# A change to a kernel

A Trainium2 kernel in raw Bass. Each change is traced through the code before it is run; then its result is given, and at the end why.

## The inputs

From the reference program:

~~~python
D_MODEL = 1024
BATCH = 1
SEQ = 256
DEPTH = 2
CHUNK = 64
N_A = DEPTH // 2
N_B = DEPTH - N_A
N_DENSE = (DEPTH + 1) // 2
N_MOE = DEPTH // 2
GMLP_CHUNK = 128
A_FFN = 6 * D_MODEL
A_HALF = A_FFN // 2
A_GROUPS = 8
A_GROUP_DIM = A_HALF // A_GROUPS
B_HEAD_DIM = 64
B_HEADS = D_MODEL // B_HEAD_DIM
Q_BLOCK = 128
D_FF = ((8 * D_MODEL // 3 + 255) // 256) * 256
N_EXPERTS = 8
TOP_K = 2
D_EXPERT = 7 * D_MODEL // 2
RMS_EPS = 1e-6
NEG_INF = -1e30
HEAD_DIM = 64
ROT_DIM = HEAD_DIM // 4
ROPE_THETA = 500000.0
DIL_GROUPS = ((128, 1), (512, 4), (2048, 16))
HEADS_PER_DIL_GROUP = 2
N_HEADS_A = len(DIL_GROUPS) * HEADS_PER_DIL_GROUP
N_HEADS_B = 6
N_HEADS_M = 4
MOBA_BLOCK = 256
MOBA_TOPK = 3
MOBA_Q_CHUNK = 32
N_MEM = 256
D_FF_2 = 4 * D_MODEL
N_BRANCH = 3
WIDTH_A = N_HEADS_A * HEAD_DIM
WIDTH_A_OUT = HEADS_PER_DIL_GROUP * HEAD_DIM
WIDTH_B = N_HEADS_B * HEAD_DIM
WIDTH_M = N_HEADS_M * HEAD_DIM
D_IN = 3 * WIDTH_A + 3 * WIDTH_B + WIDTH_M + N_BRANCH * D_MODEL
def setup_inputs(seed=0):
    out = dict(first_inputs(seed))
    for name, value in second_inputs(seed + 1).items():
        if name != "x":
            out[name + "_2"] = value
    return out
def setup_inputs(seed=0):
    import zlib
    import numpy as np
    out = dict(_drawn_inputs(seed))
    spreads = {}
    factors = {'a_v_norm_g': 3.173,
     'kv_norm_g': 8.0,
     'kv_b_f': 3.658,
     'k_norm_g': 3.925,
     'b_norm_g': 4.478,
     'q_norm_g': 8.0,
     'norm_mix_2': 3.945,
     'norm_mem_2': 8.0}
    for name, (base, spread) in spreads.items():
        noise = np.random.default_rng([zlib.crc32(name.encode()), seed]).standard_normal(out[name].shape)
        drawn = base * np.exp(spread * noise) if base else spread * noise
        out[name] = jnp.asarray(drawn.astype(out[name].dtype))
    for name, factor in factors.items():
        out[name] = (out[name] * factor).astype(out[name].dtype)
    return out
~~~

## The kernel

This version passes the check below. Parts that the changes do not touch are left out, as marked.

~~~python
import itertools
from contextlib import ExitStack
import concourse.bass as bass
from concourse import mybir
F32 = mybir.dt.float32
F32R = mybir.dt.float32r
BF16 = mybir.dt.bfloat16
I32 = mybir.dt.int32
U32 = mybir.dt.uint32
ALU = mybir.AluOpType
ACT = mybir.ActivationFunctionType
AX = mybir.AxisListType
P = 128
S = 256
NT = S // P
D = 1024
KC = D // P
BANK = 512
# ... lines 19 to 27 left out
HEADS = D // HD
N_EXP = 8
D_EXP = 3584
NS = D_EXP // BANK
SLOTS = P
# ... lines 33 to 103 left out
    last = [None, None]
# ... lines 105 to 124 left out
LATE = {k: n for n, k in enumerate(["A", "F", "KV", "M", "X", "Mem", "U"])}
XRS = {k: n for n, k in enumerate(["O0", "Y0", "Y"])}
H_STAGE = {k: n for n, k in enumerate(["A", "F", "B", "X", "U"])}
# ... lines 128 to 134 left out
    return keys + [("dn", N_STEP - 1, i) for i in range(2)]
EXPERT = expert_units()
N_EU = len(EXPERT)
EU = {k: n for n, k in enumerate(EXPERT)}
assert N_EU % RING == 0 and N_EU % E_RAW == 0
E_SCAT = 4
FILLS = [(), (), (), (0,), (1,), (2, 3), ()]
CAUSAL, NEAR, D4, D4OFF, D16, D16OFF = range(N_MASK)
def items_first():
    out = []
    for t in range(NT):
# ... lines 146 to 183 left out
BESIDE1 = [[0, 1], [2], [3], [4], [6], [5], [7]]
AHEAD1 = [("bi", 2, 0), ("bi", 2, 1), ("bi", 2, 1), ("bi", 2, 1), ("bi", 3, 0), None, None]
# ... lines 186 to 192 stand in the diff
            return ctx.enter_context(nc.sbuf_tensor(name, shape, dt))
        def sem(name):
            return ctx.enter_context(nc.semaphore(name))
        def two_views(name, shape):
            offset = (nc.sbuf_base + 31) // 32 * 32
            rounded = sb(name + "_r", shape, F32R)
            return nc.alloc_sbuf_tensor_at(name, shape, F32, offset=offset), rounded
        raw = sb("raw", [P, RING, UNIT])
        w_hi = sb("w_hi", [P, RING, UNIT], F32R)
        w_lo = sb("w_lo", [P, RING, UNIT], F32R)
        h = sb("h", [P, NT, D])
# ... lines 204 to 210 left out
        arena = sb("arena", [P, 6 * NT * D])
        qz, qzr = two_views("qz", [P, HEADS, S])
        kT, kTr = two_views("kT", [P, KC, S])
        cst = sb("cst", [P, N_CST])
        sml = sb("sml", [P, N_SML])
        identb = sb("identb", [P, P], BF16)
        maskb = sb("maskb", [P, N_MASK, P], BF16)
        wf2 = sb("wf2", [P, KC, 2 * HEADS], F32R)
        wr2 = wf2[:, :, 0:2 * N_EXP]
        ss = sb("ss", [P, NT])
        var = sb("var", [P, 2 * HEADS])
        sd = sb("sd", [P, 2 * HEADS])
        rs = sb("rs", [P, 2 * HEADS])
        rsn = sb("rsn", [P, len(LATE), NT])
        ssv = sb("ssv", [P, NT, NA])
        nmx = sb("nmx", [P, 2, 8])
# ... lines 227 to 232 stand in the diff
        iota8 = cst[:, C_IOTA:C_IOTA + N_EXP]
        ones = cst[:, C_ONES:C_ONES + P]
        ones2 = cst[:, C_ONES:C_ONES + S]
        mask_f = gu[:, :, :].rearrange("p t n -> p (t n)")[:, 0:N_MASK * P]
        def slab(n, width=NT * D, at=0):
            return arena[:, n * NT * D + at:n * NT * D + at + width]
        v_a = slab(0, NT * A_HALF).rearrange("p (t n) -> p t n", t=NT)
        gv_b = slab(3, A_HALF)
        wsT = slab(4, A_GROUPS * P, at=D).rearrange("p (g i) -> p g i", g=A_GROUPS)
        ws = slab(5, A_GROUPS * P).rearrange("p (g j) -> p g j", g=A_GROUPS)
        wsr = slab(5).rearrange("p (t g i) -> p t g i", t=NT, g=A_GROUPS)
        k_t = slab(0).rearrange("p (t n) -> p t n", t=NT)
# ... lines 245 to 259 left out
        ye_hi = qzr[:, 5:9, :].rearrange("p k n -> p (k n)")
        ye_lo = qzr[:, 9:13, :].rearrange("p k n -> p (k n)")
        hg = slab(0).rearrange("p (t d) -> p t d", t=NT)
        gm_b = slab(1, D)
        lg = slab(1, NT * 8, at=D).rearrange("p (t n) -> p t n", t=NT)
        mx8 = slab(1, NT * 8, at=D + 16).rearrange("p (t n) -> p t n", t=NT)
        mi8 = slab(1, NT * 8, at=D + 32).bitcast(U32).rearrange("p (t n) -> p t n", t=NT)
        mif = slab(1, NT * 8, at=D + 48).rearrange("p (t n) -> p t n", t=NT)
        gw = slab(1, NT * 4, at=D + 64).rearrange("p (t n) -> p t n", t=NT)
        one1 = slab(1, NT * 8, at=D + 80).rearrange("p (t n) -> p t n", t=NT)
        chosen = slab(1, NT * 8, at=D + 96).rearrange("p (t n) -> p t n", t=NT)
        gate1 = slab(1, NT * 8, at=D + 112).rearrange("p (t n) -> p t n", t=NT)
        gate2 = slab(1, NT * 8, at=D + 128).rearrange("p (t n) -> p t n", t=NT)
# ... lines 273 to 278 stand in the diff
        gat = slab(3, NT * 3 * D).rearrange("p (t n) -> p t n", t=NT)
        rot = pr[:, :, :].rearrange("p t n -> p (t n)")[:, 0:768].rearrange("p (f g h r) -> p f g h r", f=4, g=2, h=12)
        gfin = slab(0, D)
        Y = ctx.enter_context(nc.psum_tensor("Y", [P, 4, BANK], F32))
        U = ctx.enter_context(nc.psum_tensor("U", [P, 2, BANK], F32))
        T = ctx.enter_context(nc.psum_tensor("T", [P, 2, BANK], F32))
        logit_bank = Y[:, 0:2, :].rearrange("p a n -> p (a n)")
# ... lines 286 to 291 left out
        def branch_banks(br):
            return {0: [Y[:, 0, :], Y[:, 1, :]], 2: [U[:, 0, :], U[:, 1, :]], 1: [Y[:, 2, :], Y[:, 3, :]]}[br]
        def gathered(e):
            slot = e % 3
            if slot == 2:
                return t_hi[:, :, SLOTS:2 * SLOTS], t_lo[:, :, SLOTS:2 * SLOTS]
            tok = slice(slot * SLOTS, (slot + 1) * SLOTS)
            return x_hi[:, :, tok], x_lo[:, :, tok]
        def gather_bank(m, f):
            if m == 0 and f >= 2:
                return T[:, 3 - f, :]
# ... lines 303 to 312 stand in the diff
            return 8 * m + 2 * f + half + 1
        def expert_tokens_no(e):
# ... lines 315 to 334 left out
        hg_ready = sem("hg_ready")
# ... lines 336 to 362 left out
        h_done = sem("h_done")
# ... lines 364 to 416 left out
        r_done = sem("r_done")
# ... lines 418 to 424 left out
        e_glo = sem("e_glo")
        e_turn = sem("e_turn")
        e_comb = sem("e_comb")
        e_silu = sem("e_silu")
        e_hid = sem("e_hid")
        e_tf = sem("e_tf")
# ... lines 431 to 442 stand in the diff
        def used(key, l=None):
            n = UNITS[key] + 1
# ... lines 445 to 533 left out
        def _(sp):
# ... lines 535 to 546 left out
            sp.sem_inc(e_lo, E_RAW)
            npass = sp.alloc_register("npass")
            with sp.Fori(0, npass) as ps:
# ... lines 550 to 555 left out
                sp.wait_ge(r_done, 1)
                sp.reg_load(npass, npass_i[0:1, 0:1])
            passes = sp.value_load(npass_i[0:1, 0:1], min_val=1, max_val=2)
            units = sp.snap(passes * N_EU + (E_RAW - RING + 1))
            for l in range(DEPTH):
                for u in range(N_FIRST, N_FIRST + N_LAYER):
                    if l == 0 and u < N_FIRST + RING:
                        sp.wait_ge(e_lo, units + (u - N_FIRST))
                    if u == N_FIRST + RING:
                        sp.wait_ge(h_done, h_no("X", 1, l))
                        sp.dma_start(memr, mem.rearrange("b (t p) d -> p (b t) d", p=P)).then_inc(s_mem, 16)
                    sp.wait_ge(lo_ready, l * N_LAYER + (u + 1 - RING))
                    sp.dma_start(raw[:, unit_slot(u), :], w_layer[l, u - N_FIRST]).then_inc(loaded[unit_slot(u)], 16)
# ... lines 569 to 576 left out
        def _(pool):
# ... lines 578 to 587 left out
            pool.memset(qz[HD:HD + 1, :, :], 1.0).then_inc(s_zero, 1)
# ... lines 589 to 592 left out
            pool.dma_start(gm_b, gm_d.partition_broadcast(P)).then_inc(s_gm, 16)
            pool.wait_ge(s_gm, 16)
# ... lines 595 to 600 stand in the diff
                if l == DEPTH - 1:
                    pool.wait_ge(pv_done, item_no(N_I2 - 1, l))
                    pool.dma_start(gfin, gfin_d.partition_broadcast(P)).then_inc(s_gfin, 16)
                for t in range(NT):
                    pool.wait_ge(branch, pj_no(2, t, l))
                    pool.tensor_tensor(xr[:, t, :], gat[:, t, 0:D], gat[:, t, 2 * D:3 * D], ALU.add).then_inc(two_sums, 1)
            pool.wait_ge(s_gfin, 16)
            pool.wait_ge(h_done, h_no("X", 1, DEPTH))
            pool.tensor_tensor(gu[:, 0, :], h[:, 1, 0:BANK], gfin[:, 0:BANK], ALU.mult).then_inc(gated_half, 1)
        @block.scalar
        def _(act):
            at = [0]
            def hi(u, l=None):
# ... lines 614 to 619 left out
                act.activation(w_hi[:, s, :], raw[:, s, :], ACT.Copy).then_inc(hi_ready, 1)
# ... lines 621 to 679 left out
            def mlp_unturned(l):
                hidden(("mu", 0), ACT.Relu, "U", l)
                for c in range(1, NU):
# ... lines 683 to 695 left out
                    for p in range(2):
                        act.wait_ge(m_square, unturned(c, p, l))
                        act.activation(t_hi[:, hidden_columns(c % 2, p), :].rearrange("p k n -> p (k n)"), pr[:, p, :],
                                       ACT.Copy).then_inc(m_hi, 1)
                ahead(("md", NU - 2, 1), l)
            def split_hidden(key, chunks, l=None):
                buf = key[1] % 2
                for b in range(chunks // 2):
# ... lines 704 to 706 left out
                    act.activation(d.rearrange("p k n -> p (k n)"), T[:, T_BANK[k], :], ACT.Copy).then_inc(t_split, 1)
            def split_o0(dest, l=None):
                for g in range(2):
                    act.wait_ge(o0_scaled, half_no(g, l))
                    act.activation(dest[:, chunks_of(g, l), 0:P], turned_rows(0, g, l), ACT.Copy).then_inc(o0_hi, 1)
            def scale_o1(g, l=None):
                act.wait_ge(o1_turned, g + 1 if l is None else o1_no(l))
                c = half_of(g, l)
                act.activation(xr[:, 1, c], U[:, g, 0:c.stop - c.start], ACT.Copy).then_inc(o1_scale, 1)
            def split_o1(dest, g, l=None):
                act.wait_ge(o1_scaled, half_no(g, l))
                act.activation(dest[:, chunks_of(g, l), P:S], turned_rows(1, g, l), ACT.Copy).then_inc(o1_hi, 1)
# ... lines 719 to 738 left out
            def pT_copy(i, n, l):
                act.wait_ge(p_turned, item_no(i, l))
                act.activation(pT_sb[:, 0:n], U[:, 0, 0:n], ACT.Copy).then_inc(pT_a, 1)
# ... lines 742 to 791 left out
            def odd_heads(name, dest, g, gain):
                act.wait_ge(t_filled, filled((name, g)))
                act.activation(dest(g, 1), turned_heads(name, g, 1), ACT.Copy, scale=gain[HD:P, :]).then_inc(odd_done, 1)
# ... lines 795 to 833 left out
            for t in range(NT):
                act.wait_ge(hg_ready, t + 1)
                act.activation(xr_hi[:, t, :], hg[:, t, :], ACT.Copy, scale=late("M", t)).then_inc(xr_rounded, 1)
            act.activation(sd[:, 9:10], ones[:, 0:1], ACT.Sigmoid)
            act.wait_ge(r_diff, 1)
            act.activation(gw[:, :, 2:3], gw[:, :, 0:1], ACT.Sigmoid, scale=-1.0)
            act.activation(gw[:, :, 3:4], gw[:, :, 0:1], ACT.Sigmoid).then_inc(r_exp, 1)
            act.activation(sd[:, 10:11], ones[:, 0:1], ACT.Silu)
            act.wait_ge(unit_used, N_FIRST)
            act.sem_inc(e_used, RING)
            def gather_hi(m, f, half, n):
# ... lines 845 to 856 stand in the diff
                ld = act.snap(ps * (N_EU // E_RAW * 16))
                step0 = act.snap(ps * N_STEP)
                k = 0
                def e_hi_next():
# ... lines 861 to 864 left out
                    act.activation(w_hi[:, s, :], e_raw(k), ACT.Copy).then_inc(e_hi, 1)
# ... lines 866 to 871 left out
                for f in range(4):
                    gather_hi(0, f, 0, gath0 + (f + 1))
                def second_expert(fills):
                    for f in fills:
                        act.wait_ge(e_glo, glo0 + gathered_no(0, f, 0))
                        gather_hi(0, f, 1, gath0 + (f + 1))
                for g in range(N_STEP):
                    e, s = g // NS, g % NS
# ... lines 880 to 892 stand in the diff
                        e_ahead(EU["up", 1, 1])
                        second_expert((2,))
# ... lines 895 to 901 left out
                    act.activation(t_hi[:, 4 * (g % 2):4 * (g % 2) + 4, 0:SLOTS],
                                   T[:, g % 2, :].rearrange("p (k n) -> p k n", k=4), ACT.Copy).then_inc(e_thi, 1)
                    if g == 2:
                        second_expert((1, 0))
                    for f in FILLS[s] if e % 2 == 1 and e + 1 < N_EXP else ():
                        m = (e + 1) // 2
                        for half in range(2):
                            gather_hi(m, f, half, gath0 + (4 * m + f + 1))
                    if g == NS:
                        act.wait_ge(r_done, 1)
                        act.reg_load(npass, npass_i[0:1, 0:1])
                        passes = act.value_load(npass_i[0:1, 0:1], min_val=1, max_val=2)
                e_ahead(N_EU)
# ... lines 915 to 920 stand in the diff
            for l in range(DEPTH):
                at[0] = N_FIRST + 1 if l == 0 else at[0] - N_LAYER
# ... lines 923 to 973 left out
            for t in range(NT):
                act.wait_ge(n_var, norm_no("X") + DEPTH * 3 + t)
# ... lines 976 to 978 left out
            act.activation(xr[:, 1, 0:BANK], gu[:, 0, :], ACT.Copy, scale=rs[:, 1:2]).then_inc(out_ready, 1)
        @block.vector
        def _(dve):
            at = [0]
            steps = [0]
            def order(ins):
                steps[0] += 1
                ins.then_inc(v_step, 1)
                dve.wait_ge(v_step, steps[0])
            def lo(u, l=None):
                s = unit_slot(u)
                dve.wait_ge(hi_ready, u + 1 if l is None else l * N_LAYER + (u + 1))
                dve.tensor_tensor(w_lo[:, s, :], raw[:, s, :], w_hi[:, s, :].bitcast(F32), ALU.subtract).then_inc(lo_ready, 1)
# ... lines 992 to 1004 left out
            def row_factors(key, l=None):
                dve.tensor_scalar(var[:, 0:NT], ss[:, 0:NT], 1.0 / D, EPS, ALU.mult, ALU.add).then_inc(n_var, 1)
# ... lines 1007 to 1036 left out
            def split_o0(hi_d, lo_d, l=None):
                dve.wait_ge(o0_turned, 1 if l is None else l + 2)
                for g in range(2):
                    c = half_of(g, l)
                    dve.tensor_tensor(xr[:, 0, c], xr[:, 0, c], Y[:, g, 0:c.stop - c.start], ALU.mult).then_inc(o0_scaled, 1)
                for g in range(2):
                    dve.wait_ge(o0_hi, half_no(g, l))
                    k = chunks_of(g, l)
                    dve.tensor_tensor(lo_d[:, k, 0:P], turned_rows(0, g, l), hi_d[:, k, 0:P].bitcast(F32),
                                      ALU.subtract).then_inc(o0_done, 1)
# ... lines 1047 to 1057 left out
            def split_o1(hi_d, lo_d, g, l=None):
                dve.wait_ge(o1_hi, half_no(g, l))
                k = chunks_of(g, l)
                dve.tensor_tensor(lo_d[:, k, P:S], turned_rows(1, g, l), hi_d[:, k, P:S].bitcast(F32),
                                  ALU.subtract).then_inc(o1_done, 1)
# ... lines 1063 to 1089 left out
            def mlp_unturned(l):
# ... lines 1091 to 1095 left out
                for c in range(1, NU):
# ... lines 1097 to 1116 left out
                    for p in range(2):
                        dve.wait_ge(m_hi, unturned(c, p, l))
                        cols = hidden_columns(c % 2, p)
                        dve.tensor_tensor(t_lo[:, cols, :].rearrange("p k n -> p (k n)"), pr[:, p, :],
                                          t_hi[:, cols, :].rearrange("p k n -> p (k n)").bitcast(F32),
                                          ALU.subtract).then_inc(m_lo, 1)
                ahead(("md", NU - 2, 1), l)
            def split_hidden(key, chunks, l=None):
                buf = key[1] % 2
                for b in range(chunks // 2):
# ... lines 1127 to 1129 left out
                    dve.tensor_tensor(t_lo[:, sl, :].rearrange("p k n -> p (k n)"), T[:, T_BANK[k], :],
                                      t_hi[:, sl, :].rearrange("p k n -> p (k n)").bitcast(F32),
                                      ALU.subtract).then_inc(t_done, 1)
# ... lines 1133 to 1149 left out
            def softmax(items, beside, ready, finish, l=None):
                for i in range(-1, len(items)):
                    if i >= 0:
                        n = sum(len(o[1]) for o in items[i][1]) * P
                        dve.wait_ge(p_turned, item_no(i, l))
                        n0 = first_tiles(items[i][1]) * P
                        dve.tensor_copy(pT_sb[:, n0:n], U[:, 1, 0:n - n0]).then_inc(pT_v, 1)
                    if i + 1 < len(items):
# ... lines 1158 to 1167 left out
                        dve.tensor_reduce(most_of, logits, AX.X, ALU.max, negate=True).then_inc(mx_ready, 1)
# ... lines 1169 to 1184 left out
            for kc in range(KC):
                u, q = kc // 4, kc % 4
                dve.wait_ge(na_hi, kc + 1)
                dve.scalar_tensor_tensor(x_lo[:, kc, :], T[:, kc % 2, q // 2 * S:(q // 2 + 1) * S],
                                         sml[:, G_A + kc:G_A + kc + 1], x_hi[:, kc, :].bitcast(F32),
                                         ALU.mult, ALU.subtract).then_inc(na_lo if q < 2 else t_done, 1)
                dve.wait_ge(*((part_hi, 3 * u + q + 1) if q < 3 else (hi_ready, u + 1)))
                dve.tensor_tensor(w_lo[:, u, quarter(q)], raw[:, u, quarter(q)], w_hi[:, u, quarter(q)].bitcast(F32),
                                  ALU.subtract).then_inc(part_lo if q < 3 else lo_ready, 1)
# ... lines 1194 to 1226 left out
            dve.tensor_scalar(var[:, 0:NT], ss[:, :], 1.0 / A_HALF, EPS, ALU.mult, ALU.add).then_inc(n_var, 1)
# ... lines 1228 to 1232 left out
            for j in range(0, NT * A_GROUPS, 2):
                t, g = j // A_GROUPS, j % A_GROUPS
                dve.wait_ge(t_filled, filled(("sp", j)))
                dve.tensor_scalar(v_a[:, t, g * A_GD:(g + 1) * A_GD], spatial_bank(j),
                                  sml[:, G_BT + g:G_BT + g + 1], None, ALU.add).then_inc(sp_v, 1)
            dve.wait_ge(sp_v, A_GROUPS * NT // 2)
            dve.wait_ge(sp_a, A_GROUPS * NT // 2)
            dve.sem_inc(t_done, NT * A_GROUPS)
# ... lines 1241 to 1256 left out
            dve.tensor_tensor(wf2[:, :, HEADS:2 * HEADS], wf, wf2[:, :, 0:HEADS].bitcast(F32),
                              ALU.subtract).then_inc(f_wf, 1)
            def head_norm(rows, key, after):
# ... lines 1260 to 1264 left out
                dve.tensor_scalar(var[:, :], var[:, :], 1.0 / HD, EPS, ALU.mult, ALU.add).then_inc(n_var, 1)
# ... lines 1266 to 1287 left out
            dve.tensor_tensor(wr2[:, :, N_EXP:2 * N_EXP], wr, wr2[:, :, 0:N_EXP].bitcast(F32),
                              ALU.subtract).then_inc(r_wr, 1)
            dve.wait_ge(f_e, 1)
            dve.tensor_scalar(fa[0:HEADS, :], fe[0:HEADS, :], 1.0, None, ALU.add).then_inc(f_z, 1)
# ... lines 1292 to 1295 left out
            dve.tensor_tensor_scan(ncum[0:HEADS, :], ones2[0:HEADS, :], fa[0:HEADS, :], 0.0, ALU.mult, ALU.subtract).then_inc(ncum_ready, 1)
# ... lines 1297 to 1367 left out
            dve.memset(comb.bitcast(F32), 0.0).then_inc(e_comb, 1)
# ... lines 1369 to 1396 left out
            def row_remainder(t):
                dve.wait_ge(xr_rounded, t + 1)
                dve.scalar_tensor_tensor(xr_lo[:, t, :], hg[:, t, :], late("M", t), xr_hi[:, t, :].bitcast(F32),
                                         ALU.mult, ALU.subtract).then_inc(xr_split, 1)
# ... lines 1401 to 1409 left out
            dve.tensor_copy(npass_i[:, :], most[:, 1:2]).then_inc(r_done, 1)
            def gate_table(g0):
                dve.wait_ge(r_exp, 1)
                for t in range(NT):
                    dve.tensor_scalar(gate1[:, t, :], iota8, mif[:, t, 0:1], gw[:, t, 2:3], ALU.is_equal, ALU.mult)
                    last = dve.tensor_scalar(gate2[:, t, :], iota8, mif[:, t, 1:2], gw[:, t, 3:4], ALU.is_equal, ALU.mult)
                last.then_inc(g_step, 1)
                dve.wait_ge(g_step, g0 + 1)
                dve.tensor_tensor(gates[:, :, 0:N_EXP], gate1, gate2, ALU.add).then_inc(g_step, 1)
                dve.wait_ge(g_step, g0 + 2)
            def gather_lo(m, f, half, n):
                dve.wait_ge(e_ghi, n)
                rounded, dest = gathered(2 * m + half)
# ... lines 1423 to 1453 stand in the diff
                    s = expert_slot(k)
                    dve.wait_ge(e_hi, base + (k + 1))
                    dve.tensor_tensor(w_lo[:, s, :], e_raw(k), w_hi[:, s, :].bitcast(F32), ALU.subtract).then_inc(e_lo, 1)
# ... lines 1457 to 1461 left out
                for f in range(4):
                    if f == 2:
                        e_lo_next()
                    gather_lo(0, f, 0, gath0 + gathered_no(0, f, 0))
                def second_expert(fills):
                    for f in fills:
                        gather_lo(0, f, 1, gath0 + gathered_no(0, f, 1))
                for g in range(N_STEP):
# ... lines 1470 to 1476 stand in the diff
                        e_ahead(EU["up", 0, 2])
                        second_expert((3,))
# ... lines 1479 to 1484 left out
                        dve.wait_ge(e_used, base + (EU["up", 0, 3] + 1 + RING))
                    dve.tensor_tensor(pr[:, 0, :], gu[:, 0, :], U[:, 1, :], ALU.mult).then_inc(e_hid, 1)
# ... lines 1487 to 1493 stand in the diff
                    dve.tensor_tensor(t_lo[:, sl, 0:SLOTS], T[:, g % 2, :].rearrange("p (k n) -> p k n", k=4),
                                      t_hi[:, sl, 0:SLOTS].bitcast(F32), ALU.subtract).then_inc(e_tlo, 1)
# ... lines 1496 to 1517 stand in the diff
            for b in range(2):
                c = slice(b * BANK, (b + 1) * BANK)
                dve.wait_ge(e_last_hi, b + 1)
                dve.tensor_tensor(ye_lo[:, c], Y[:, b, :], ye_hi[:, c].bitcast(F32), ALU.subtract).then_inc(e_last, 1)
            for l in range(DEPTH):
# ... lines 1523 to 1528 left out
                dve.wait_ge(y_tile, l * 2 + sums_no("bo"))
# ... lines 1530 to 1539 stand in the diff
                    add_last(1).then_inc(h_done, 1)
                split_rows("nX", x_hi, x_lo, layer_gain(l, 0), l, groups=2)
# ... lines 1542 to 1546 left out
                after_h("X", l)
                ahead(("in", 0, 0), l)
                row_scale(h, "X", l)
# ... lines 1550 to 1618 left out
                def all_branches(t):
# ... lines 1620 to 1622 left out
                    dve.tensor_tensor(xr[:, t, :], xr[:, t, :], gat[:, t, D:2 * D], ALU.add).then_inc(xr_ready, 1)
# ... lines 1624 to 1635 left out
                for n, signal in enumerate((wo_half, lo_ready)):
                    half = slice(n * UNIT // 2, (n + 1) * UNIT // 2)
                    dve.tensor_tensor(w_lo[:, s, half], raw[:, s, half], w_hi[:, s, half].bitcast(F32),
                                      ALU.subtract).then_inc(signal, 1)
# ... lines 1640 to 1648 left out
            dve.wait_ge(h_done, h_no("X", 0, DEPTH))
            order(dve.scalar_tensor_tensor(xr[:, 0, :], h[:, 0, :], 1.0, h[:, 0, :], ALU.mult, ALU.mult, accum_out=ss[:, 0:1]))
            dve.tensor_scalar(var[:, 0:1], ss[:, 0:1], 1.0 / D, EPS, ALU.mult, ALU.add).then_inc(n_var, 1)
            dve.wait_ge(n_sd, norm_no("X") + DEPTH * 3)
# ... lines 1653 to 1655 left out
            for n in range(2):
# ... lines 1657 to 1661 left out
                dve.tensor_tensor(h[:, 1, c], h[:, 1, c], Y[:, NT + n, :], ALU.add).then_inc(h_done, 1)
                dve.wait_ge(h_done, h_no("X", 1, DEPTH) + n)
# ... lines 1664 to 1667 left out
            dve.scalar_tensor_tensor(var[:, 1:2], ss[:, 1:2], 1.0 / D, ss[:, 0:1], ALU.mult, ALU.add).then_inc(n_var, 1)
            dve.wait_ge(n_sd, norm_no("X") + DEPTH * 3 + 1)
# ... lines 1670 to 1674 left out
        def _(pe):
# ... lines 1676 to 1872 left out
            def mlp(name, dname, n_chunks, chunks, per, between, l=None, moved=None):
# ... lines 1874 to 1880 left out
                for c in range(n_chunks):
                    banks = hid_banks((name, c))
# ... lines 1883 to 1932 left out
            def softmax(items, value, beside, l=None):
                def logits(i):
# ... lines 1935 to 1941 left out
                    def add(n, width, rows, keys, last):
# ... lines 1943 to 1969 left out
                for i in range(len(items)):
# ... lines 1971 to 1973 left out
                    n0 = first_tiles(outs)
# ... lines 1975 to 2132 left out
            pe.matmul(U[:, 0, 32:32 + N_EXP], ones, chosen[:, 1, :], start=False, stop=True).then_inc(r_place, 1)
# ... lines 2134 to 2147 left out
            def put_back(j, bank):
                t, n = j // 2, j % 2
                c = slice(n * BANK, (n + 1) * BANK)
                pe.matmul(bank, comb[:, t * P:(t + 1) * P], ye_hi[:, c], start=True, stop=False)
                pe.matmul(bank, comb[:, t * P:(t + 1) * P], ye_lo[:, c], start=False, stop=True).then_inc(e_scat, 1)
            npass = pe.alloc_register("npass")
            with pe.Fori(0, npass) as ps:
                disp0 = pe.snap(ps * (N_EXP // 2))
                n0 = pe.snap(ps * N_EXP)
# ... lines 2157 to 2164 stand in the diff
                    if g >= 1:
                        pe.wait_ge(e_hid, step0 + g)
                    if g % NS == 0 and g > 0:
                        pe.wait_ge(e_glo, gath0 + expert_tokens_no(g // NS))
                    g_hi, g_lo = gathered(g // NS)
                    for j in range(4):
# ... lines 2171 to 2173 left out
                        for q in range(4):
                            if g == 0 and j < 2 and q in (0, 2):
                                pe.wait_ge(e_glo, gath0 + (2 * j + q // 2 + 1))
# ... lines 2177 to 2179 left out
                                            kc == 0, kc == KC - 1)
                        last.then_inc(e_used, 1)
# ... lines 2182 to 2188 stand in the diff
                        r = expert_slot(k)
                        pe.wait_ge(e_lo, base + (k + 1 + E_RAW))
                        for q in range(2):
                            c = 4 * (g % 2) + 2 * i + q
                            for n in range(2):
                                w = slice(q * D + n * BANK, q * D + (n + 1) * BANK)
                                last = products(Y[:, n, :], t_hi[:, c, 0:SLOTS], t_lo[:, c, 0:SLOTS], w_hi[:, r, w], w_lo[:, r, w],
                                                s == 0 and i == 0 and q == 0, s == NS - 1 and i == 1 and q == 1)
                        last.then_inc(e_used, 1)
                def e_down_last():
                    g = N_STEP - 1
                    pe.wait_ge(e_tlo, step0 + N_STEP)
                    for i in range(2):
# ... lines 2202 to 2204 left out
                        for n in range(2):
                            for q in range(2):
                                c = 4 * (g % 2) + 2 * i + q
                                w = slice(q * D + n * BANK, q * D + (n + 1) * BANK)
                                last = products(Y[:, n, :], t_hi[:, c, 0:SLOTS], t_lo[:, c, 0:SLOTS], w_hi[:, r, w], w_lo[:, r, w],
# ... lines 2210 to 2213 left out
                for g in range(N_STEP):
                    e, s = g // NS, g % NS
# ... lines 2216 to 2232 stand in the diff
                        last.then_inc(e_turn, 1)
                    for f in FILLS[s] if e % 2 == 1 and e + 1 < N_EXP else ():
# ... lines 2235 to 2243 stand in the diff
                        pe.wait_ge(e_glo, gath0 + gathered_no(0, 3 - g, 1))
                    pe.wait_ge(e_hid, step0 + (g + 1))
# ... lines 2246 to 2249 left out
                        e_down(g - 1, (1,))
                e_down_last()
# ... lines 2252 to 2258 stand in the diff
                for t in range(NT):
                    put_back(2 * t + n, Y[:, 2 * t + n, :])
                keep_warm(1 + n)
            for l in range(DEPTH):
                if l == 0:
                    turn_first("nX", h, h_tile("X", l), l)
                    keep_warm(6)
                for c in range(NQ):
                    if c == 0:
                        up_moved(("in", 0), pair(0), "nX", h, h_tile("X", l), l)
# ... lines 2269 to 2315 left out
                y_rows = lambda t, l=l: pe.wait_ge(xr_ready, xr_no(("Y0", "Y")[t], l))
# ... lines 2317 to 2401 left out
def kernel(**inputs):
# ... lines 2403 to 2408 left out
    for at, name in ((G_A, "a_norm_g"), (G_F, "f_norm_g"), (G_KV, "kv_norm_g"), (G_B, "b_norm_g"), (G_M, "m_norm_g")):
# ... lines 2410 to 2420 left out
    arrays = {"x": a["x"], "mem": a["mem_2"], "cst": cst, "masks": masks, "sml": sml, "gv": a["a_v_norm_g"].reshape(-1), "gm": a["m_norm_g"].reshape(-1),
              "gfin": a["norm_final_2"], "a_w_spatial": a["a_w_spatial"],
              "kv_f": np.ascontiguousarray(a["kv_w"][:, 2 * D:]), "m_w_router": a["m_w_router"],
              "w_first": first, "w_expert": expert, "w_layer": layer}
    nc = bacc.Bacc("TRN2", target_bir_lowering=False, num_devices=1)
    args, feeds = [], {}
    for name, v in arrays.items():
# ... lines 2428 to 2432 stand in the diff
~~~

## The check

Each version is built for the chip and then run in the instruction-level simulator with its race detector on. The run must end, and the outputs must be finite and agree with the reference within bounds. A version can fail by a data race, a semaphore race, a deadlock, NaN or inf, wrong values, a read of memory that it has not written, or a refusal by the build. The simulator fills memory that was never written with NaN and refuses most reads of bytes that still belong to an earlier tile.

## Change 1, to the kernel above

~~~diff
--- before.py
+++ after.py
@@ -186,7 +186,7 @@
 BESIDE2 = [[6, 7], [8, 9], [10, 11], [12, 13], [14, 15], [16, 17], [18, 19], [20], [21]]
 N_I1, N_I2 = len(ITEMS1), len(ITEMS2)
 def program(nc, x, mem, cst_d, masks_d, sml_d, gv_d, gm_d, gfin_d, a_w_spatial, kv_f, m_w_router, w_first, w_expert,
-            w_layer, out):
+            w_layer, y_rows, out):
     ctx = ExitStack()
     with ctx:
         def sb(name, shape, dt=F32):
@@ -227,6 +227,7 @@
         sums = sb("sums", [P, NT, HEADS])
         rsum = sb("rsum", [P, NT, HEADS])
         npass_i = sb("npass_i", [P, 1], I32)
+        y_at = sb("y_at", [P, 2 * NT], I32)
         ident = cst[:, C_ID:C_ID + P]
         tri = cst[:, C_TRI:C_TRI + P]
         iota = cst[:, C_IOTA:C_IOTA + P]
@@ -273,6 +274,14 @@
         gates = slab(1, NT * 16, at=D + 144).rearrange("p (t n) -> p t n", t=NT)
         place = slab(1, NT * 16, at=D + 176).rearrange("p (t n) -> p t n", t=NT)
         most = slab(1, 2, at=D + 208)
+        both_places = slab(1, NT * 8, at=D + 224).rearrange("p (t n) -> p t n", t=NT)
+        first_place = slab(1, NT * 8, at=D + 240).rearrange("p (t n) -> p t n", t=NT)
+        two_places = slab(1, NT * 2, at=D + 256).rearrange("p (t n) -> p t n", t=NT)
+        in_last = slab(1, NT * 2, at=D + 260).rearrange("p (t n) -> p t n", t=NT)
+        served = slab(1, NT * 2, at=D + 264).rearrange("p (t n) -> p t n", t=NT)
+        row_of = slab(1, NT * 2, at=D + 268).rearrange("p (t n) -> p t n", t=NT)
+        y_sb = qz[:, 5:9, :].rearrange("p k n -> p (k n)")
+        y_got = [slab(0, D), slab(0, D, at=D), slab(1, D), qz[:, 9:13, :].rearrange("p k n -> p (k n)")]
         qkv = slab(0, NT * 3 * D).rearrange("p (t n) -> p t n", t=NT)
         km = qkv[:, :, NQ * BANK:NQ * BANK + 2 * W_M]
         memr = slab(3).rearrange("p (t n) -> p t n", t=NT)
@@ -303,10 +312,8 @@
             return Y[:, 3 - f % 2, :]
         def turned_gather(m, f, half):
             return gather_bank(m, f).rearrange("p (i c) -> p i c", i=2)[:, :, half * SLOTS:(half + 1) * SLOTS]
-        def back_steps(e):
-            return {3: (0, 1), 4: (2, 3)} if e == 0 else {1: (0, 1), 2: (2, 3)}
-        def turn_step(e):
-            return 5 if e == 0 else 3
+        turn_step = 3
+        add_step = 4
         def gathered_no(m, f, half):
             if m == 0:
                 return 8 - f if half else f + 1
@@ -431,12 +438,16 @@
         e_thi = sem("e_thi")
         e_tlo = sem("e_tlo")
         e_yhi = sem("e_yhi")
+        y_zero = sem("y_zero")
+        y_cleared = sem("y_cleared")
+        y_out = sem("y_out")
+        y_index = sem("y_index")
+        y_back = sem("y_back")
+        y_added = sem("y_added")
         e_half = sem("e_half")
         e_last_hi = sem("e_last_hi")
         e_last = sem("e_last")
-        e_y = sem("e_y")
         e_scat = sem("e_scat")
-        e_add = sem("e_add")
         e_pass = sem("e_pass")
         s_out = sem("s_out")
         block = ctx.enter_context(nc.Block())
@@ -595,6 +606,20 @@
             for t in range(NT):
                 pool.wait_ge(h_done, h_no("B", t))
                 pool.tensor_tensor(hg[:, t, :], h[:, t, :], gm_b, ALU.mult).then_inc(hg_ready, 1)
+            pool.memset(gm_b[0:1, :], 0.0).then_inc(y_zero, 1)
+            pool.wait_ge(y_zero, 1)
+            pool.dma_start(y_rows[N_EXP * SLOTS:N_EXP * SLOTS + 1, :], gm_b[0:1, :]).then_inc(y_cleared, 16)
+            pool.wait_ge(y_cleared, 16)
+            npass = pool.alloc_register("npass")
+            with pool.Fori(0, npass) as ps:
+                written = pool.snap(ps * (16 * N_EXP))
+                pool.wait_ge(y_index, ps + 1)
+                pool.wait_ge(y_out, written + 16 * N_EXP)
+                for n in range(2 * NT):
+                    pool.indirect_dma_start(y_got[n], None, y_rows[:, :], bass.IndirectOffsetOnAxis(
+                        y_at[:, n:n + 1].bitcast(U32), 0)).then_inc(y_back, 16)
+                pool.wait_ge(r_done, 1)
+                pool.reg_load(npass, npass_i[0:1, 0:1])
             pool.wait_ge(h_done, h_no("X", 1, 0))
             pool.memset(qz[:, :, :], 0.0).then_inc(s_zero, 1)
             for l in range(DEPTH):
@@ -845,12 +870,21 @@
                 act.wait_ge(e_gath, n)
                 dest = gathered(2 * m + half)[0]
                 act.activation(dest[:, 2 * f:2 * f + 2, :], turned_gather(m, f, half), ACT.Copy).then_inc(e_ghi, 1)
-            def output():
+            def output(e):
+                if e == 0:
+                    act.wait_ge(y_added, ps + 1)
+                else:
+                    act.wait_ge(y_out, out0 + 16 * e)
                 for n in range(2):
-                    last = act.activation(ye_hi[:, n * BANK:(n + 1) * BANK], Y[:, n, :], ACT.Copy)
+                    last = act.activation(y_sb[:, n * BANK:(n + 1) * BANK], Y[:, n, :], ACT.Copy)
                 last.then_inc(e_yhi, 1)
+                act.wait_ge(e_yhi, n0 + (e + 1))
+                at = (e - 1) % N_EXP * SLOTS
+                act.dma_start(y_rows[at:at + SLOTS, :], y_sb).then_inc(y_out, 16)
             npass = act.alloc_register("npass")
             with act.Fori(0, npass) as ps:
+                n0 = act.snap(ps * N_EXP)
+                out0 = act.snap(ps * (16 * N_EXP))
                 gath0 = act.snap(ps * (2 * N_EXP))
                 glo0 = act.snap(ps * (4 * N_EXP))
                 base = act.snap(ps * N_EU)
@@ -880,13 +914,13 @@
                     if s == 1 and e >= 1:
                         e_ahead(EU["up", g, 0])
                         act.wait_ge(e_used, base + (EU["dn", g - 2, 1] + 1 + RING))
-                        output()
+                        output(e)
                     if g == 0:
                         e_ahead(EU["up", 0, 1])
                         second_expert((3,))
                         e_ahead(EU["up", 0, 2])
                         act.wait_ge(e_used, base + RING)
-                        output()
+                        output(0)
                         act.wait_ge(e_used, base + (EU["up", 0, 1] + 1 + RING))
                         act.activation(gu[:, 0, :], U[:, 0, :], ACT.Silu).then_inc(e_silu, 1)
                     if g == 1:
@@ -915,6 +949,7 @@
             act.wait_ge(e_used, passes * N_EU + 1)
             hi(N_FIRST, 0)
             act.wait_ge(e_half, passes)
+            act.wait_ge(y_out, passes * (16 * N_EXP))
             act.activation(ye_hi[:, 0:BANK], Y[:, 0, :], ACT.Copy).then_inc(e_last_hi, 1)
             act.wait_ge(e_used, passes * N_EU + RING)
             act.activation(ye_hi[:, BANK:D], Y[:, 1, :], ACT.Copy).then_inc(e_last_hi, 1)
@@ -1423,31 +1458,43 @@
                 k = slice(2 * f, 2 * f + 2)
                 dve.tensor_tensor(dest[:, k, :], turned_gather(m, f, half), rounded[:, k, :].bitcast(F32),
                                   ALU.subtract).then_inc(e_glo, 1)
-            def output_lo(n):
-                dve.wait_ge(e_yhi, n)
-                for b in range(2):
-                    c = slice(b * BANK, (b + 1) * BANK)
-                    last = dve.tensor_tensor(ye_lo[:, c], Y[:, b, :], ye_hi[:, c].bitcast(F32), ALU.subtract)
-                last.then_inc(e_y, 1)
             def add_gated(e, j, bank):
                 hs = h[:, j // 2, j % 2 * BANK:(j % 2 + 1) * BANK]
                 return dve.scalar_tensor_tensor(hs, bank, gates[:, j // 2, e:e + 1], hs, ALU.mult, ALU.add)
-            def put_back(e, j, n, banks):
-                dve.wait_ge(e_scat, n)
-                add_gated(e, j, banks[j]).then_inc(e_add, 1)
+            def find_rows():
+                places = place[:, :, 0:N_EXP]
+                dve.tensor_tensor(both_places, chosen, places, ALU.mult)
+                order(dve.tensor_tensor(first_place, one1, places, ALU.mult))
+                dve.tensor_reduce(two_places[:, :, 0], first_place, AX.X, ALU.add)
+                dve.tensor_scalar(in_last, mif[:, :, 0:2], float(N_EXP - 1), float(SLOTS), ALU.is_equal, ALU.mult)
+                order(dve.tensor_reduce(two_places[:, :, 1], both_places, AX.X, ALU.add))
+                order(dve.tensor_tensor(two_places[:, :, 1], two_places[:, :, 1], two_places[:, :, 0], ALU.subtract))
+                order(dve.tensor_tensor(two_places, two_places, in_last, ALU.add))
+                dve.tensor_scalar(served, two_places, -0.5, None, ALU.is_gt)
+                order(dve.scalar_tensor_tensor(row_of, mif[:, :, 0:2], float(SLOTS), two_places, ALU.mult, ALU.add))
+                order(dve.scalar_tensor_tensor(served, two_places, SLOTS - 0.5, served, ALU.is_gt, ALU.subtract))
+                order(dve.scalar_tensor_tensor(row_of, row_of, float(-N_EXP * SLOTS), served, ALU.add, ALU.mult))
+                order(dve.tensor_scalar(row_of, row_of, -1.0, float(N_EXP * SLOTS), ALU.mult, ALU.add))
+                dve.tensor_copy(y_at[:, :], row_of.rearrange("p t n -> p (t n)")).then_inc(y_index, 1)
+            def add_rows():
+                dve.wait_ge(y_back, back0 + 16 * 2 * NT)
+                for n in range(2):
+                    for t in range(NT):
+                        last = dve.scalar_tensor_tensor(h[:, t, :], y_got[2 * t + n], gw[:, t, 2 + n:3 + n], h[:, t, :],
+                                                        ALU.mult, ALU.add)
+                last.then_inc(y_added, 1)
             def next_pass():
                 places = place[:, :, 0:N_EXP]
                 dve.tensor_scalar(places, places, -float(SLOTS), None, ALU.add).then_inc(e_pass, 1)
                 dve.wait_ge(e_pass, ps + 1)
                 dispatch(0)
-            in_loop = [Y[:, 2, :], Y[:, 3, :], Y[:, 2, :], Y[:, 3, :]]
+            dve.sem_inc(y_added, 1)
             npass = dve.alloc_register("npass")
             with dve.Fori(0, npass) as ps:
-                n0 = dve.snap(ps * N_EXP)
+                back0 = dve.snap(ps * (16 * 2 * NT))
                 base = dve.snap(ps * N_EU)
                 step0 = dve.snap(ps * N_STEP)
                 gath0 = dve.snap(ps * (4 * N_EXP))
-                scat0 = dve.snap(ps * (N_EXP * E_SCAT))
                 k = 0
                 def e_lo_next():
                     nonlocal k
@@ -1470,7 +1517,6 @@
                     e, s = g // NS, g % NS
                     if s == 1 and e >= 1:
                         e_ahead(EU["up", g, 0])
-                        output_lo(n0 + (e + 1))
                     if s == 0 and e % 2 == 1 and e + 1 < N_EXP:
                         dispatch((e + 1) // 2)
                     if g == 0:
@@ -1487,7 +1533,6 @@
                     if g >= 1:
                         e_ahead(EU["dn", g - 1, 1] - (1 if g == N_STEP - 1 else 0))
                     else:
-                        output_lo(n0 + 1)
                         e_ahead(EU["up", 0, 3])
                     dve.wait_ge(e_thi, step0 + (g + 1))
                     sl = slice(4 * (g % 2), 4 * (g % 2) + 4)
@@ -1496,22 +1541,23 @@
                     if g == 2:
                         second_expert((1, 0))
                         gate_table(ps * 2)
-                    if s in back_steps(e):
-                        for j in back_steps(e)[s]:
-                            put_back((e - 1) % N_EXP, j, scat0 + (e * E_SCAT + j + 1), in_loop)
+                    if (e, s) == (N_EXP - 2, 3):
+                        find_rows()
+                    if (e, s) == (N_EXP - 1, add_step):
+                        add_rows()
                     if g == NS - 1:
                         dve.wait_ge(r_done, 1)
                         dve.reg_load(npass, npass_i[0:1, 0:1])
                         passes = dve.value_load(npass_i[0:1, 0:1], min_val=1, max_val=2)
-                    if s == turn_step(e):
-                        dve.wait_ge(e_turn, n0 + (e + 1))
+                    if (e, s) == (N_EXP - 1, turn_step):
+                        dve.wait_ge(e_turn, ps + 1)
                         dve.tensor_copy(comb, Y[:, 2, 0:S]).then_inc(e_comb, 1)
                     for f in FILLS[s] if e % 2 == 1 and e + 1 < N_EXP else ():
                         m = (e + 1) // 2
                         for half in range(2):
                             gather_lo(m, f, half, gath0 + gathered_no(m, f, 1))
                     if g == N_STEP - 2:
-                        dve.wait_ge(e_comb, n0 + N_EXP)
+                        dve.wait_ge(e_comb, ps + 2)
                         next_pass()
                 e_ahead(N_EU)
             lo(N_FIRST, 0)
@@ -1530,10 +1576,9 @@
                 def add_last(t):
                     if l > 0:
                         return add_tile(t)
-                    back = passes * (N_EXP * E_SCAT)
-                    dve.wait_ge(e_scat, back + (t + 1))
+                    dve.wait_ge(e_scat, t + 1)
                     add_gated(N_EXP - 1, 2 * t, Y[:, 2 * t, :])
-                    dve.wait_ge(e_scat, back + (t + 3))
+                    dve.wait_ge(e_scat, t + 3)
                     return add_gated(N_EXP - 1, 2 * t + 1, Y[:, 2 * t + 1, :])
                 add_last(0).then_inc(h_done, 1)
                 if l == 0:
@@ -2157,8 +2202,8 @@
                 base = pe.snap(ps * N_EU)
                 step0 = pe.snap(ps * N_STEP)
                 gath0 = pe.snap(ps * (4 * N_EXP))
-                scat0 = pe.snap(ps * (N_EXP * E_SCAT))
                 pe.wait_ge(e_disp, disp0 + 1)
+                pe.wait_ge(e_comb, ps + 1)
                 for f in range(4):
                     gather(0, f)
                 def e_up(g):
@@ -2182,7 +2227,7 @@
                 def e_down(g, units):
                     e, s = g // NS, g % NS
                     if s == 0 and 0 in units:
-                        pe.wait_ge(e_y, n0 + (e + 1))
+                        pe.wait_ge(e_yhi, n0 + (e + 1))
                     pe.wait_ge(e_tlo, step0 + (g + 1))
                     for i in units:
                         k = EU["dn", g, i]
@@ -2216,17 +2261,7 @@
                     e_up(g)
                     if g >= 1:
                         e_down(g - 1, (0,))
-                    if s in back_steps(e):
-                        if 0 in back_steps(e)[s]:
-                            pe.wait_ge(e_comb, n0 + (e + 1))
-                            if e == 0:
-                                pe.wait_ge(e_glo, gath0 + gathered_no(0, 0, 1))
-                        for j in back_steps(e)[s]:
-                            if j >= 2:
-                                pe.wait_ge(e_add, scat0 + (e * E_SCAT + j - 1))
-                            put_back(j, Y[:, 2 + j % 2, :])
-                    if s == turn_step(e):
-                        pe.wait_ge(e_add, scat0 + (e * E_SCAT + 4))
+                    if (e, s) == (N_EXP - 1, turn_step):
                         for t in range(NT):
                             c = slice(e % 2 * SLOTS, (e % 2 + 1) * SLOTS)
                             last = pe.transpose(Y[:, 2, t * P:(t + 1) * P], disp[e // 2 % 2][:, t, c].bitcast(F32), ident)
@@ -2235,9 +2270,7 @@
                         m = (e + 1) // 2
                         if f == 0:
                             pe.wait_ge(e_disp, disp0 + (m + 1))
-                        elif f == 1:
-                            pe.wait_ge(e_comb, n0 + (e + 2))
-                        else:
+                        elif f >= 2:
                             pe.wait_ge(e_glo, gath0 + gathered_no(m, f - 2, 1))
                         gather(m, f)
                     if g < 2:
@@ -2252,7 +2285,7 @@
                 pe.wait_ge(r_done, 1)
                 pe.reg_load(npass, npass_i[0:1, 0:1])
             passes = pe.value_load(npass_i[0:1, 0:1], min_val=1, max_val=2)
-            pe.wait_ge(e_comb, passes * N_EXP + 1)
+            pe.wait_ge(e_comb, passes + 1)
             pe.wait_ge(e_glo, passes * (4 * N_EXP))
             for n in range(2):
                 pe.wait_ge(e_last, n + 1)
@@ -2428,5 +2461,6 @@
         feeds[f"in_{name}"] = v
         args.append(nc.dram_tensor(f"in_{name}", v.shape, mybir.dt.from_np(v.dtype), kind="ExternalInput").ap())
     out = nc.dram_tensor("out", (1, S, D), F32, kind="ExternalOutput").ap()
-    program(nc, *args, out)
+    y_rows = nc.dram_tensor("y_rows", (N_EXP * SLOTS + 1, D), F32).ap()
+    program(nc, *args, y_rows, out)
     return run_bass_kernel_spmd(nc, [feeds], core_ids=[0]).results[0]["out"]
~~~

### Trace

1. Hunks in order.
- `program` gains DRAM `y_rows` (1025 x 1024 F32). SBUF gains `y_at` (16 bytes per partition).
- New views in slab 1 at D+224 to D+272. `y_sb` is qz[5:9]. `y_got` is slab 0 twice, slab 1's first D columns, and qz[9:13].
- `back_steps` goes; `turn_step` = 3 and `add_step` = 4. Six semaphores come; `e_y` and `e_add` go.
- Pool zeroes row 1024, then per pass gathers four [128, 1024] tiles.
- ACT copies Y[0:2] to `y_sb` and DMAs it to `y_rows`.
- DVE: `output_lo` and `put_back` go; `find_rows` and `add_rows` come. `comb` is made once per pass.
- PE: in-loop put-backs and their waits go; `e_yhi` replaces `e_y`; one `e_comb` wait is added at loop entry.
- `kernel` creates `y_rows`.

2. Do the new views overlap? `place` is 32 columns from D+176, ending at D+208; `most` ends at D+210. `both_places` is 224-240, `first_place` 240-256, then four blocks of 4 up to 272. They are disjoint and inside a slab of 2048. Lines 245 to 259 are left out, so other tenants of these slabs are not visible.

3. Row arithmetic. For a place p of expert x below 7 in pass 0, `two_places` = p. `served` is first 1 when p > -0.5, then (p > 127.5) - served: -1 in range, 0 on either side. `row_of` becomes (128x + p - 1024) * -1, and then 1024 minus that, which is 128x + p. Out of range gives 1024, the zeroed row. For expert 7, 128 is added: in pass 0 p + 128 is out of range, and in pass 1 p - 128 + 128 is p. That matches `at = (e - 1) % N_EXP * SLOTS`, because e = 0 writes expert 7's rows from the previous pass. The final pass of expert 7 stays with `put_back` after the loop. The arithmetic closes, granted a zero-based `place`, whose making is left out.

4. Is every gathered row written? Pool clears row 1024 and waits `y_cleared` 16. Eight DMAs per pass cover rows 0 to 1023, and Pool waits `written + 16 * N_EXP`, i.e. 128 in pass 0. In pass 0 rows 896-1023 hold old Y contents, but no index selects them.

5. `y_sb` reuse: e = 1 waits y_out 16, e = 7 waits 112, so a single DMA is in flight. The DMA of each e waits `e_yhi` n0 + e + 1 first. In pass 1, e = 0 waits y_added 2: one from `dve.sem_inc(y_added, 1)`, one from `add_rows`, which waited y_back 64, which Pool issued after y_out 128. Rows and `y_sb` are therefore both free. After the loop ACT waits `passes * (16 * N_EXP)` before `ye_hi` overwrites those bytes.

6. `y_got` targets: slab 0 held `hg`, last read by `row_remainder` on DVE and by ACT before `xr_rounded`. Pool's gathers wait y_index, which DVE raises at g = 45, behind both. `gm_b` is read by the row-clear DMA, waited through y_cleared. `ye_lo` is no longer written inside the loop, and after it DVE writes the bytes only after reading them.

7. Deadlock? DVE at (7,4), g = 53, waits y_back; Pool waits y_index (g = 45) and the eighth y_out; ACT issues that at g = 50. Nothing ACT needs up to g = 50 comes from DVE at g = 53. No cycle.

8. PE banks. Inside the loop Y[0:2] is now read only by ACT, and `e_yhi` increments on the second copy. The transposes into Y[2] at g = 52 follow `e_glo` at g = 42, which covers the m = 3 readers. For m = 1, f = 1 the former `e_comb` wait goes, but g = 7 waits the gathers of m = 0. In pass 1 `e_comb >= ps + 1` = 2 orders the copy of Y[2] before the gather. Outside the loop `e_comb` totals passes + 1 and `e_scat` counts 1 to 4, matching t + 1 and t + 3.

9. `find_rows` on DVE. Each dependent pair has an `order` between. `served` is written without a wait, then `order(row_of)` covers it before `served` is read. But `order` waits for a Python count, `dve.wait_ge(v_step, steps[0])`, inside `dve.Fori`. In pass 0 the count is exact. In pass 1 v_step already has the first trip's eight, so every wait passes at once, and after the loop the later `order` calls would be eight behind. Other in-loop waits on counts that rise in each pass use `ps`, as in `gate_table(ps * 2)`. This is a race if npass is 2; 512 choices over 8 experts average 64 against 128 slots, so that trip may not run for the checked input.

10. `add_rows` runs in every pass. Issue order: (n=0,t=0), (0,1), (1,0), (1,1). The third reads and rewrites `h[:, 0, :]`, which the first wrote; the fourth does so with the second's `h[:, 1, :]`. Only `last.then_inc(y_added, 1)` signals, and no wait stands between the four. Does an instruction in between suffice? The Trainium skill's VectorE page says the drain does not make a same-engine read after write safe; its measurement found one intervening DVE op cured the stale read, yet the compiler treats such a pair as needing a semaphore. The code's own usage is stricter: in `find_rows` the ordered `row_of` write and the next `row_of` read already have the `served` instruction between, and still the write is under `order`. So at the same distance of two, `h` lacks the wait that `row_of` has.

11. Operand legality. `indirect_dma_start` is on Pool, `y_at` is int32 viewed as U32, y_got is [P, 1024] for 128 rows. `gw[:, t, 2 + n:3 + n]` is a [P, 1] scalar; `r_exp` was awaited in `gate_table`. No GpSimd operand lies in PSUM. Pool's memset of partition 0 follows its own reads of that partition on the same core, and `y_zero` is awaited before the DMA.

12. Weighing. DMA ordering, banks, counts and indices close. Left are the unordered read-after-write of `h` in `add_rows`, met at g = 53 on every run, and the static `order` counts, met only on a second trip. Both are accesses to the same SBUF bytes with no semaphore between. Real values might still come out right with the spacing, so a detector that accepts in-order DVE execution would let it pass. The forecast is a data race on `h`.

Verdict before the run: it fails with a data race (chance of passing: 42 in 100).

### Result

The version failed with a data race.

~~~text
RaceCondition: Single-core race (core 0)
WRITE(arena) without proper synchronization with prior op READ(arena) which is Pool instruction #22, but this WRITE is only synchronized with Pool instructions through #16.
Prior Instruction I-1905 :  PL TensorTensor wait:S[h_done]>=6 out=[dt.float32@arena_set+1024:[[12288, 128], [1, 1024]]] in=[dt.float32@h_set+1024:[[2048, 128], [1, 1024]], dt.float32@arena_set+2048:[[12288, 128], [1, 1024]]] op=AluOpType.mult  update:S[hg_ready]++1
Current Instruction I-1906 :  PL Memset out=[dt.float32@arena_set+2048:[[12288, 1], [1, 1024]]] mode=Const constant=0  update:S[y_zero]++1
~~~

## Trying a fix

I-1905, Pool instruction #22, is the t = 1 `hg` multiply: it reads `gm_b` at arena+2048 and raises `hg_ready`. The new `pool.memset(gm_b[0:1, :], 0.0)`, I-1906, overwrites partition 0 of those bytes. Pool never waits on `hg_ready`, so the write is synchronized only through #16. Step 11 relied on program order on the same core. A repair must let both multiplies complete before the memset; waiting for `hg_ready` to reach NT covers both. The same slip is in `add_rows`: the n = 1 pair reads and rewrites `h` without waiting for the n = 0 pair. In `find_rows`, `order` repeats fixed counts inside `Fori`, so a second trip is unordered; counts must follow `ps`. `y_added` and `y_index` can carry these waits without another semaphore.

~~~diff
--- before.py
+++ after.py
@@ -607,4 +607,5 @@
                 pool.wait_ge(h_done, h_no("B", t))
                 pool.tensor_tensor(hg[:, t, :], h[:, t, :], gm_b, ALU.mult).then_inc(hg_ready, 1)
+            pool.wait_ge(hg_ready, NT)
             pool.memset(gm_b[0:1, :], 0.0).then_inc(y_zero, 1)
             pool.wait_ge(y_zero, 1)
@@ -614,5 +615,5 @@
             with pool.Fori(0, npass) as ps:
                 written = pool.snap(ps * (16 * N_EXP))
-                pool.wait_ge(y_index, ps + 1)
+                pool.wait_ge(y_index, ps * 9 + 9)
                 pool.wait_ge(y_out, written + 16 * N_EXP)
                 for n in range(2 * NT):
@@ -873,5 +874,5 @@
             def output(e):
                 if e == 0:
-                    act.wait_ge(y_added, ps + 1)
+                    act.wait_ge(y_added, ps * 2 + 1)
                 else:
                     act.wait_ge(y_out, out0 + 16 * e)
@@ -1463,17 +1464,22 @@
                 return dve.scalar_tensor_tensor(hs, bank, gates[:, j // 2, e:e + 1], hs, ALU.mult, ALU.add)
             def find_rows():
+                index_steps = [0]
+                def settle(ins):
+                    index_steps[0] += 1
+                    ins.then_inc(y_index, 1)
+                    dve.wait_ge(y_index, ps * 9 + index_steps[0])
                 places = place[:, :, 0:N_EXP]
                 dve.tensor_tensor(both_places, chosen, places, ALU.mult)
-                order(dve.tensor_tensor(first_place, one1, places, ALU.mult))
+                settle(dve.tensor_tensor(first_place, one1, places, ALU.mult))
                 dve.tensor_reduce(two_places[:, :, 0], first_place, AX.X, ALU.add)
                 dve.tensor_scalar(in_last, mif[:, :, 0:2], float(N_EXP - 1), float(SLOTS), ALU.is_equal, ALU.mult)
-                order(dve.tensor_reduce(two_places[:, :, 1], both_places, AX.X, ALU.add))
-                order(dve.tensor_tensor(two_places[:, :, 1], two_places[:, :, 1], two_places[:, :, 0], ALU.subtract))
-                order(dve.tensor_tensor(two_places, two_places, in_last, ALU.add))
+                settle(dve.tensor_reduce(two_places[:, :, 1], both_places, AX.X, ALU.add))
+                settle(dve.tensor_tensor(two_places[:, :, 1], two_places[:, :, 1], two_places[:, :, 0], ALU.subtract))
+                settle(dve.tensor_tensor(two_places, two_places, in_last, ALU.add))
                 dve.tensor_scalar(served, two_places, -0.5, None, ALU.is_gt)
-                order(dve.scalar_tensor_tensor(row_of, mif[:, :, 0:2], float(SLOTS), two_places, ALU.mult, ALU.add))
-                order(dve.scalar_tensor_tensor(served, two_places, SLOTS - 0.5, served, ALU.is_gt, ALU.subtract))
-                order(dve.scalar_tensor_tensor(row_of, row_of, float(-N_EXP * SLOTS), served, ALU.add, ALU.mult))
-                order(dve.tensor_scalar(row_of, row_of, -1.0, float(N_EXP * SLOTS), ALU.mult, ALU.add))
+                settle(dve.scalar_tensor_tensor(row_of, mif[:, :, 0:2], float(SLOTS), two_places, ALU.mult, ALU.add))
+                settle(dve.scalar_tensor_tensor(served, two_places, SLOTS - 0.5, served, ALU.is_gt, ALU.subtract))
+                settle(dve.scalar_tensor_tensor(row_of, row_of, float(-N_EXP * SLOTS), served, ALU.add, ALU.mult))
+                settle(dve.tensor_scalar(row_of, row_of, -1.0, float(N_EXP * SLOTS), ALU.mult, ALU.add))
                 dve.tensor_copy(y_at[:, :], row_of.rearrange("p t n -> p (t n)")).then_inc(y_index, 1)
             def add_rows():
@@ -1483,5 +1489,7 @@
                         last = dve.scalar_tensor_tensor(h[:, t, :], y_got[2 * t + n], gw[:, t, 2 + n:3 + n], h[:, t, :],
                                                         ALU.mult, ALU.add)
-                last.then_inc(y_added, 1)
+                    last.then_inc(y_added, 1)
+                    if n == 0:
+                        dve.wait_ge(y_added, ps * 2 + 2)
             def next_pass():
                 places = place[:, :, 0:N_EXP]
~~~

The `hg_ready` wait ends both reads of `gm_b` before the memset. `y_added` starts at 1 and gains two per pass, so ACT waits for 2 * ps + 1 and the second `h` pair for 2 * ps + 2. `find_rows` raises `y_index` nine times, and Pool waits for all nine. These counts close. The remaining risk is a later fault hidden behind this early stop, in reused arena bytes, DRAM rows or left-out lines; passing is somewhat more likely than not. Chance of passing: 64 in 100.

The patched version passed the check.

The run confirms the patched version under the checker; it was not run on a chip. The reported pair is cured: `pool.wait_ge(hg_ready, NT)` stands between reads and write. No run tested the `h` wait or the `y_index` counts alone, and whether a second trip ran is not shown. Pool gives up starting the memset before the second multiply completes, and DVE starting the n = 1 pair before the n = 0 pair completes. No part of the change is lost.

## Why change 1 failed

The deciding rule comes from the message: Pool program order alone does not count as synchronization, even between an instruction and the one right behind it. A Pool read like this one is finished, for the checker, only once a wait or an explicit drain covers its completion, and the later wait on `y_zero` orders the DMA behind the memset, not the memset behind the multiply. Before the change Pool did not write `gm_b` at this point.

A chip would probably not be harmed by this pair. Both operands start at partition 0, so core 0 reads and writes partition 0, and by the Trainium skill's GPSIMD page a core starts the next instruction after finishing its own share of the last. Not run.

The trace in hindsight. The forecast was right, but by a wrong cause. It was decided in step 10, on `h` in `add_rows`, a pair the message does not name.

Step 11 met the real pair and closed it: "follows its own reads of that partition on the same core". That is true of the cores, yet no wait orders the two, and the checker wants one. Step 6 named only the row-clear DMA as a reader of `gm_b`, omitting the two multiplies.

Step 12 is false: "Left are the unordered read-after-write of `h`" and the `order` counts. The memset after the multiply was left too.

The runs do not settle the doubts of steps 9 and 10: the message stopped at an earlier pair, and the patched version mended both together with the memset. Their arithmetic stands in the printed lines, and the patched version counts nine on `y_index` and two on `y_added` in each pass. Step 8 leaned on the left-out body of `expert_tokens_no`.

To carry over. When a change reuses a buffer by adding a Pool write after a Pool instruction that reads the same bytes, look for a wait between the two that covers the reader's completion; being on the same queue, or even the same core, did not satisfy this checker.
